# A change to a kernel

A Trainium2 kernel in raw Bass. Each change is traced through the code before it is run; then its result is given, and at the end why.

## The inputs

From the reference program:

~~~python
D_MODEL = 1024
BATCH = 1
SEQ = 512
DEPTH = 2
GRID_W = 64
CTX_LEN = 256
EPS = 1e-6
ROPE_THETA = 10000.0
Q_BLOCK = 128
A_HEADS = 8
A_NOPE = 64
A_ROPE = 32
A_V = 64
A_QK = A_NOPE + A_ROPE
KV_LORA = 256
Q_LORA = 768
A_WIDTH = A_HEADS * A_V
B_HEADS = 4
B_DK = 64
B_DV = 128
B_KW = B_HEADS * B_DK
B_WIDTH = B_HEADS * B_DV
GATE_RANK = 16
GATE_TAU = 16.0
CHUNK = 64
C_HEADS = 16
C_HD = 64
C_WIDTH = C_HEADS * C_HD
WIN_ROWS = 8
WIN_COLS = 16
EVEN_SPLITS = (Q_LORA, KV_LORA, A_ROPE, A_WIDTH, B_KW, B_KW, B_WIDTH, 2 * GATE_RANK, B_WIDTH)
EVEN_IN = sum(EVEN_SPLITS)
ODD_IN = 4 * C_WIDTH
N_EVEN = (DEPTH + 1) // 2
N_ODD = DEPTH // 2
HEAD_DIM = 64
N_HEADS_MOBA = 8
N_HEADS_DIL = 8
N_HEADS_EVEN = N_HEADS_MOBA + N_HEADS_DIL
EVEN_WIDTH = N_HEADS_EVEN * HEAD_DIM
MOBA_BLOCK = 256
MOBA_TOPK = 3
MOBA_Q_CHUNK = 32
DIL_PAIRS = ((128, 1), (512, 4), (2048, 16))
N_HEADS_DIFF = 8
DIFF_HEAD_DIM = 64
DIFF_WIDTH = N_HEADS_DIFF * 2 * DIFF_HEAD_DIM
DIFF_Q_BLOCK = 128
def setup_inputs(seed=0):
    out = dict(first_inputs(seed))
    for name, value in second_inputs(seed + 1).items():
        if name != "x":
            out[name + "_2"] = value
    return out
def setup_inputs(seed=0):
    import zlib
    import numpy as np
    out = dict(_drawn_inputs(seed))
    spreads = {}
    factors = {'norm_g': 2.777,
     'ev_q_norm': 8.0,
     'ev_w_uq': 3.455,
     'ev_kv_norm': 8.0,
     'ev_q_gain': 8.0,
     'ev_k_gain': 8.0,
     'ev_gate_b': 6.049,
     'ev_gla_norm': 5.365,
     'od_q_gain': 8.0,
     'od_k_gain': 8.0,
     'od_rpb': 8.0,
     'even_norm_2': 7.739,
     'odd_lambda_q1_2': 7.984,
     'odd_lambda_k1_2': 5.828,
     'odd_lambda_k2_2': 5.196,
     'odd_subln_2': 3.956,
     'ffn_conv_b_2': 8.0,
     'ffn_norm_2': 3.674}
    for name, (base, spread) in spreads.items():
        noise = np.random.default_rng([zlib.crc32(name.encode()), seed]).standard_normal(out[name].shape)
        drawn = base * np.exp(spread * noise) if base else spread * noise
        out[name] = jnp.asarray(drawn.astype(out[name].dtype))
    for name, factor in factors.items():
        out[name] = (out[name] * factor).astype(out[name].dtype)
    return out
~~~

## The kernel

This version passes the check below. Parts that the changes do not touch are left out, as marked.

~~~python
import math
from contextlib import ExitStack
import numpy as np
# ... lines 4 to 9 stand in the diff
D, L, C = 1024, 512, 256
N = L + C
KC = D // 128
SLOTS, TILE = 8, 1024
D_FF = 2816
FC = D_FF // 128
# ... lines 16 to 25 left out
FIRST_TILE = {}
_at = 0
for _name, _n in STREAM:
    FIRST_TILE[_name] = _at
# ... lines 30 to 33 left out
for _name, _n in [("ada_b", 48), ("norm_g", 16), ("q_norm", 6), ("kv_norm", 2), ("q_gain", 1), ("k_gain", 1),
# ... lines 35 to 37 left out
    _at += _n
# ... lines 39 to 41 left out
for _name, _n in [("ident", 128), ("pair_ones", 128), ("tri", 256), ("strict", 256), ("keep", 256),
                  ("rot_mla", 128), ("rot", 128), ("rope_mla", 1024), ("window", 64)]:
    CON[_name] = _at
    _at += _n
NCON = _at
# ... lines 47 to 53 stand in the diff
            if name not in sems:
                sems[name] = ctx.enter_context(nc.semaphore(name))
            return sems[name]
        top = [0]
# ... lines 58 to 70 stand in the diff
        MG = SB[:, area(32):top[0]].rearrange("p (c s) -> p c s", s=2)
        STAT = SB[:, area(64):top[0]]
# ... lines 73 to 80 stand in the diff
            if isinstance(i, int):
# ... lines 82 to 94 stand in the diff
        KT = view(TMP + 4608, 2, N)
        ATT = view(TMP + 6144, 2, 512)
        ST = view(TMP + 7168, 6, 256)
        OT = view(BIG + GV * N, 4, N)
        def tiles(name, n, body):
            g0 = FIRST_TILE[name]
            head = (-g0) % SLOTS + SLOTS
            for t in range(min(head, n)):
                body(t // 8, t % 8, (g0 + t) // SLOTS, (g0 + t) % SLOTS)
            full = max(0, (n - head) // SLOTS)
            def turn(eng):
                def one(i):
                    for j in range(SLOTS):
                        body(i + (head + j) // 8, (head + j) % 8, i + (g0 + head) // SLOTS, j)
                if full >= 2:
                    with eng.Fori(0, full) as i:
                        one(i)
                elif full == 1:
                    one(0)
                for t in range(head + SLOTS * full, n):
                    body(t // 8, t % 8, (g0 + t) // SLOTS, (g0 + t) % SLOTS)
            return turn
        ev_base = {}
# ... lines 118 to 125 left out
        for name, n, split in [("ev_in", EV_CHUNKS, "both"), ("uq", 8, "both"), ("ukv", 12, "both"), ("ev_out", 8, "dve"),
                               ("od_q", 8, "both"), ("od_kv", 16, "both"), ("od_z", 8, "both"), ("od_out", 8, "dve"),
                               ("e2_in", 24, "both"), ("e2_out", 8, "dve"), ("up0", 44, "dve"), ("down0", 8, "dve"),
                               ("df_in", 24, "both"), ("df_out", 8, "dve"), ("up1", 44, "dve"), ("down1", 8, "dve")]:
# ... lines 130 to 136 left out
        def wait_projected(eng, name):
            a, d = after(name)
            eng.wait_ge(sem("evac_act"), a)
            eng.wait_ge(sem("evac_dve"), d)
# ... lines 141 to 149 left out
        def project_pe(pe, name, n, src, k, ntok, m=128, ready=None):
            a0, d0, split = ev_base[name]
            if a0:
                pe.wait_ge(sem("evac_act"), a0)
            if d0:
                pe.wait_ge(sem("evac_dve"), d0)
            banks = 8 if ntok == L else 4
            def body(q, s, rnd, slot):
                pe.wait_ge(sem(f"w_ready{slot}"), (rnd + 1) * 16)
                if not (isinstance(q, int) and 8 * q + s < banks):
                    if split == "both":
                        cnt = q * 4 + ((s // 2 - 3) if banks == 8 else ((s - 4) // 2 + 1))
                        pe.wait_ge(sem("evac_dve" if s % 2 else "evac_act"), cnt + (d0 if s % 2 else a0))
                    else:
                        pe.wait_ge(sem("evac_dve"), q * 8 + (s + 1 - banks + d0))
                for c in range(k):
                    if ready and isinstance(q, int) and 8 * q + s == 0:
                        pe.wait_ge(sem(ready[0]), ready[1] + c + 1)
                    for b, lo, hi in halves(ntok):
                        bank = s if banks == 8 else 2 * (s % 4) + b
                        last = pe.matmul(PS[0:m, bank, 0:hi - lo], W[:, slot, c * 128:c * 128 + m],
                                         src[:, c, lo:hi], start=(c == 0), stop=(c == k - 1))
                last.then_inc(sem("tile_used"), 1)
            tiles(name, n, body)(pe)
        def modulate(pe, dst, slot):
# ... lines 175 to 177 left out
            last.then_inc(sem("tile_used"), 1)
# ... lines 179 to 193 left out
        def mixed_take(eng, parity, copy, biased):
            def group(t, pair, rnd, slot, ada):
                if pair % 2 != parity:
                    return
                static = isinstance(t, int)
                eng.wait_ge(sem("tile_used"), (16 + 2 * t + 2 if t < 24 else 64 + 5 * (t - 23)) if static else t.used)
                number = t if static else t.number
                first = number + 16 if not static or t < 24 else 40 + 4 * (t - 24)
                for k in range(ada):
# ... lines 203 to 208 stand in the diff
            return PS[0:m, 2 * (s % 4):2 * (s % 4) + 2, :].rearrange("p b n -> p (b n)")[:, 0:N]
        def evac_act(act, name, n, dst, ntok, m=128):
            g0 = FIRST_TILE[name]
            def body(q, s, rnd, slot):
                if s % 2 == 0:
                    act.wait_ge(sem("tile_used"), q * 8 + (g0 + s + 1))
                    act.activation(dst[:, q * 8 + s, 0:ntok], result(s, ntok, m), ACT.Copy)\
                       .then_inc(sem("evac_act"), 1)
            tiles(name, n, body)(act)
        def evac_dve(v, name, n, dst, ntok, m=128):
            g0 = FIRST_TILE[name]
            def body(q, s, rnd, slot):
                if s % 2:
                    v.wait_ge(sem("tile_used"), q * 8 + (g0 + s + 1))
                    v.tensor_copy(dst[:, q * 8 + s, 0:ntok], result(s, ntok, m)).then_inc(sem("evac_dve"), 1)
            tiles(name, n, body)(v)
        def residual_dve(v, name, ntok, gate):
            g0 = FIRST_TILE[name]
            for t in range(8):
                v.wait_ge(sem("tile_used"), g0 + t + 1)
                parts = halves(ntok)
# ... lines 230 to 235 left out
                last.then_inc(sem("evac_dve"), 1)
        norm_no = {}
        def norm(name, chunks):
            if name not in norm_no:
                norm_no[name] = (len(norm_no), sum(c for _, c in norm_no.values()))
                norm_no[name] = (norm_no[name][0], chunks)
            names = list(norm_no)
            i = names.index(name)
            return i, sum(norm_no[x][1] for x in names[:i])
        for _n, _c in [("n_ev", 8), ("n_q", 6), ("n_kv", 2), ("n_od", 8), ("n_e2", 8), ("n_f0", 8),
                       ("n_df", 8), ("n_f1", 8), ("n_fin", 8)]:
            norm(_n, _c)
        def norm_act(act, name, src, sq, chunks, ntok, width, eps, rs, ready):
# ... lines 249 to 251 left out
            for c in range(chunks):
                if not callable(ready):
                    act.wait_ge(sem("evac_dve"), evacuated(ready)[1] + c + 1)
                act.activation(sq[:, c, 0:ntok], src[:, c, 0:ntok], ACT.Square).then_inc(sem("squared"), 1)
            act.wait_ge(sem("summed"), i + 1)
            act.activation(rs, result(0, ntok), ACT.Ln, bias=EPSV[:, eps:eps + 1], scale=1.0 / width).then_inc(sem("rs_log"), 1)
# ... lines 258 to 266 left out
        def norm_dve(v, name, src, dst, chunks, ntok, rs, gain):
            i, c0 = norm(name, chunks)
            v.wait_ge(sem("rs_ready"), i + 1)
            for c in range(chunks):
# ... lines 271 to 273 left out
                last.then_inc(sem("normed"), 1)
        def wait_normed(eng, name):
            i, c0 = norm(name, 0)
            eng.wait_ge(sem("normed"), c0 + norm_no[name][1])
        def shift_act(act, name, layer):
            i, c0 = norm(name, 0)
            for c in range(KC):
                act.wait_ge(sem("normed"), c0 + c + 1)
# ... lines 282 to 285 left out
        class Heads:
            made = []
            normed = rotated = 0
# ... lines 289 to 310 left out
            def pool(self, g):
                def body(i):
                    peeled = isinstance(i, int) and i == 0
                    for j in range(self.ring):
                        x = self.src[:, i * self.ring + j, 0:self.ntok]
                        if self.ones is not None:
                            if not peeled:
                                g.wait_ge(sem("h_summed"), i * self.ring + (self.n0 + j + 1 - self.ring))
                            g.sem_inc(sem("pool_turn"), 1)
                            g.tensor_tensor(self.SQ[:, j, :], x, x, ALU.mult).then_inc(sem("h_squared"), 1)
                    for j in range(self.ring):
                        x = self.src[:, i * self.ring + j, 0:self.ntok]
                        if self.rope:
                            if self.ones is not None:
                                g.wait_ge(sem("h_normed"), i * self.ring + (self.n0 + j + 1))
                            if not peeled:
                                g.wait_ge(sem("h_done"), i * self.ring + (self.r0 + j + 1 - self.ring))
                            g.sem_inc(sem("pool_turn"), 1)
                            g.tensor_tensor(self.T1[:, j, :], x[:, 0:L], self.rope[1], ALU.mult).then_inc(sem("h_cos"), 1)
                self.pairs(g, body)
            def pe(self, pe):
                def body(i):
# ... lines 333 to 351 left out
            def act(self, act):
                if self.ones is None:
                    return
                def body(i):
                    peeled = isinstance(i, int) and i == 0
                    for j in range(self.ring):
                        act.wait_ge(sem("h_summed"), i * self.ring + (self.n0 + j + 1))
                        if not peeled:
                            act.wait_ge(sem("h_normed"), i * self.ring + (self.n0 + j + 1 - self.ring))
                        ps = PS[0:self.parts, 2 * j:2 * j + 2, :].rearrange("p b n -> p (b n)")[:, 0:self.ntok]
                        act.activation(self.RS[:, j, :], ps, ACT.Ln, bias=EPSV[0:self.parts, 0:1],
                                       scale=1.0 / self.width).then_inc(sem("h_log"), 1)
                    for j in range(self.ring):
                        act.wait_ge(sem("h_log"), i * self.ring + (self.n0 + j + 1))
                        act.activation(self.RS[:, j, :], self.RS[:, j, :], ACT.Exp, scale=-0.5).then_inc(sem("h_rs"), 1)
                self.pairs(act, body)
            def dve(self, v):
                def body(i):
# ... lines 370 to 389 left out
            def wait(self, eng):
                if self.rope:
                    eng.wait_ge(sem("h_done"), self.r0 + self.chunks)
                if self.ones is not None:
                    eng.wait_ge(sem("h_normed"), self.n0 + self.chunks)
        class Turn:
# ... lines 396 to 406 left out
            def pe(self, pe):
                for u, unit in enumerate(self.blocks):
                    if u >= 4:
                        k = u - 4
                        if not self.split:
                            pe.wait_ge(sem("turn_dve"), self.d0 + k + 1)
                        elif k % 2:
                            pe.wait_ge(sem("turn_dve"), self.d0 + k // 2 + 1)
                        else:
                            pe.wait_ge(sem("turn_act"), self.a0 + k // 2 + 1)
# ... lines 417 to 419 left out
            def act(self, act, take):
                for u in range(0, len(self.blocks), 2):
                    act.wait_ge(sem("turned"), self.u0 + u + 1)
                    take(act, u, self.ps(u)).then_inc(sem("turn_act"), 1)
            def dve(self, v, take):
                for u in (range(1, len(self.blocks), 2) if self.split else range(len(self.blocks))):
                    v.wait_ge(sem("turned"), self.u0 + u + 1)
                    take(v, u, self.ps(u)).then_inc(sem("turn_dve"), 1)
            def wait(self, eng):
                if self.split:
                    eng.wait_ge(sem("turn_act"), self.a0 + (len(self.blocks) + 1) // 2)
                    eng.wait_ge(sem("turn_dve"), self.d0 + len(self.blocks) // 2)
                else:
                    eng.wait_ge(sem("turn_dve"), self.d0 + len(self.blocks))
        class Attention:
# ... lines 435 to 469 left out
            def lens(self, t):
                lo, hi = self.keys[t]
                return lo, hi, hi - lo
            def pool(self, g):
                def body(i):
                    peeled = isinstance(i, int) and i == 0
                    for a in range(2):
                        if not peeled:
                            g.wait_ge(sem("scored"), self.at(i, 0, 0) + ((a + 1) * self.T - 2 * self.T - 1))
                        if self.h0 or not (peeled and a == 0):
                            g.wait_ge(sem("staged"), i * 2 + (self.h0 + a))
                        if self.prep and not (peeled and a == 0):
                            g.wait_ge(sem("bias_ready"), i * 2 + a)
                        c1 = g.tensor_copy(self.QS[:, a, :], self.q_of(i + self.i0, a))
                        if self.stage_k:
                            c1.then_inc(sem("q_staged"), 1)
                            g.wait_ge(sem("q_staged"), i * 2 + (self.k0 + a + 1))
                            c1 = g.tensor_copy(self.KS[:, a, :], self.k_of(i + self.i0, a))
                        c1.then_inc(sem("staged"), 1)
                        if self.prep:
                            g.wait_ge(sem("staged"), i * 2 + (self.h0 + a + 1))
                            self.prep(g, i, a, peeled, self)
                self.around(g, body)
            def pe(self, pe):
                T, T2 = self.T, 2 * self.T
                def scores(i, s):
                    a, t = divmod(s, T)
                    if t == 0:
                        pe.wait_ge(sem("staged"), i * 2 + (self.h0 + a + 1))
                    if not (isinstance(i, int) and i == 0 and s < 2):
                        pe.wait_ge(sem("masked" if self.bias else "exped"), self.at(i, s, 2) - (self.m_off() if self.bias else 0))
                    lo, hi, n = self.lens(t)
# ... lines 502 to 519 left out
                def values(i, s):
                    a, t = divmod(s, T)
                    lo, hi, n = self.lens(t)
# ... lines 523 to 529 left out
                def body(i):
                    peeled = isinstance(i, int) and i == 0
                    for s in range(T2):
                        scores(i, s)
                        if s >= 1:
                            turns(i, s - 1)
                        elif not peeled:
                            turns(i - 1, T2 - 1)
                        if s >= 2:
                            values(i, s - 2)
                        elif not peeled:
                            values(i - 1, T2 - 2 + s)
# ... lines 542 to 548 left out
            def act(self, act):
                T, T2 = self.T, 2 * self.T
                def exps(i, s):
# ... lines 552 to 554 left out
                    if not (isinstance(i, int) and i == 0 and s < 2):
                        act.wait_ge(sem("p_turned"), self.at(i, s, 2))
                        act.wait_ge(sem("o_out"), self.at(i, s, 4)) if not (isinstance(i, int) and i == 0 and s < 4) else None
# ... lines 558 to 562 left out
                def outs(i, s):
# ... lines 564 to 567 left out
                    act.activation(self.PT[:, s % 2, 0:n],
                                   PS[:, 4:6, :].rearrange("p b n -> p (b n)")[:, 0:n], ACT.Copy).then_inc(sem("p_out"), 1)
                def body(i):
                    peeled = isinstance(i, int) and i == 0
                    for s in range(T2):
                        exps(i, s)
                        if s >= 1:
                            outs(i, s - 1)
                        elif not peeled:
                            outs(i - 1, T2 - 1)
                self.around(act, body, lambda: outs(self.n - 1, T2 - 1))
            def dve(self, v):
                T, T2 = self.T, 2 * self.T
                def maxima(i, s):
# ... lines 582 to 587 left out
                    if self.bias:
                        v.wait_ge(sem("exped"), self.at(i, s, 2)) if not (isinstance(i, int) and i == 0 and s < 2) else None
                        parts = self.bias(v, i, a, t)
# ... lines 591 to 603 left out
                    else:
                        v.tensor_reduce(STAT[:, 16 + s % 2:17 + s % 2], ps[:, 0:n], AX.X, ALU.max).then_inc(sem("max_raw"), 1)
# ... lines 606 to 624 left out
                def body(i):
                    peeled = isinstance(i, int) and i == 0
                    for s in range(T2):
                        maxima(i, s)
                        if s >= 2:
                            normal(i, s - 2)
                        elif not peeled:
                            normal(i - 1, T2 - 2 + s)
# ... lines 633 to 641 left out
        h_gla = Heads(OT, 4, N, normalise=(ONES, lambda c: vec_("gla_norm", c)), width=128, tmp=TMP, ring=4)
        h_q = Heads(QH, 8, N, 96, (ones96, lambda c: vec_("q_gain", 0, 96)), 96, mla, TMP)
# ... lines 644 to 648 left out
        att_mla = Attention(0, 4, lambda i, a: QH[:, i * 2 + a, :], lambda i, a: KH[:, i * 2 + a, :], 96, N, N, KEYS_MLA,
                            96 ** -0.5, V1, 64, cols(64, lambda i, a: i * 2 + a), O1, cols(64, lambda i, a: i * 2 + a), TMP, stage_k=False)
        assert att_mla.end <= TMP + 4608, att_mla.end - TMP
# ... lines 652 to 658 stand in the diff
        h_ok = Heads(KO, 8, N, 128, (pair, lambda c: vec_("od_k_gain")), 64, None, TMO, 4)
        turn_vo = Turn([[VFO[:, 4 * g + c, b * 128:b * 128 + 128] for c in range(4)] for b in range(6) for g in range(2)], 512, True)
        OO = view(TMO, 4, D)
        BIAS = view(BIG + 14336, 2, 1024)
        ZERO = SB[:, BIG + 16384:BIG + 16640]
# ... lines 664 to 677 left out
        def split_place(att, p_at, s_at, ktok, bias):
            w = max(ktok, 512)
            att.P, att.PT = view(p_at, 2, w), view(p_at + 2 * w, 2, w)
            att.QS = view(p_at + 4 * w, 2, att.qtok, att.parts)
            att.KS = view(s_at, 2, ktok, att.parts)
            att.SM = view(s_at + 2 * ktok, 2, w)
        att_od = Attention(0, 8, rows(QO, L), rows(KO, N), 64, L, N, [(0, N)] * 4, 0.125, VTO, 64, cols(64, lambda i, a: i * 2 + a),
                           OO, cols(64, lambda i, a: i * 2 + a), TMO, bias=window_bias, prep=window_prep)
        split_place(att_od, TMO + 4096, BIG + 16704, N, True)
# ... lines 687 to 693 stand in the diff
        ROPE = SB[:, con_at + CON["rope_mla"]:con_at + CON["rope_mla"] + 1024]
        std = (con_("rot", 128), ROPE[:, 0:L], ROPE[:, L:2 * L])
        OFE = view(BIG, 8, L)
# ... lines 697 to 718 left out
        LAMS = SB[:, SE_AT + 2560:SE_AT + 2560 + 256]
        NLAM = STAT[:, 24:25]
        turn_vd, att_df, turn_od = vturn(), causal_attention(0, 8, 0, diff=(MIX, NLAM)), oturn()
        att_od.m0, att_e0.m0, att_e1.m0, att_df.m0 = 0, 64, 96, 128
        att_od.x0, att_mla.r0 = 0, 0
# ... lines 724 to 730 stand in the diff
        def gain_vec(name, off=0):
            aps = [vec_(name, off + c) for c in range(8 if name not in ("q_norm", "kv_norm") else (6 if name == "q_norm" else 2))]
            return lambda c, b: aps[c]
# ... lines 734 to 740 stand in the diff
        @block.sync
        def _(sp):
            sp.dma_start(SB[:, con_at:con_at + NCON], con).then_inc(sem("loaded"), 16)
            sp.dma_start(SB[:, vec_at:vec_at + NVEC], vec).then_inc(sem("loaded"), 16)
            sp.dma_start(COND.rearrange("p (c s) -> p c s", s=2), cond).then_inc(sem("loaded"), 16)
            sp.dma_start(GWB, gate_w).then_inc(sem("loaded"), 16)
            for s in range(SLOTS):
                sp.dma_start(W[:, s, :], weights[s]).then_inc(sem(f"w_ready{s}"), 16)
            sp.dma_start(X[:, :, :], tokens).then_inc(sem("x_in"), 16)
            def weights_until(r0, r1):
                with sp.Fori(r0, r1) as r:
                    for s in range(SLOTS):
                        sp.wait_ge(sem("tile_used"), r * SLOTS + (s + 1 - SLOTS))
                        sp.dma_start(W[:, s, :], weights[r * SLOTS + s]).then_inc(sem(f"w_ready{s}"), 16)
# ... lines 755 to 770 left out
            for g in range(TILES // SLOTS * SLOTS, TILES):
                sp.wait_ge(sem("tile_used"), g + 1 - SLOTS)
                sp.dma_start(W[:, g % SLOTS, :], weights[g]).then_inc(sem(f"w_ready{g % SLOTS}"), 16)
            for c in range(0, KC, 2):
                sp.wait_ge(sem("normed"), norm("n_fin", 0)[1] + c + 2)
                sp.dma_start(out[:, c:c + 2, :], H5[:, c:c + 2, :]).then_inc(sem("stored"), 16)
            sp.wait_ge(sem("stored"), KC // 2 * 16)
        @block.gpsimd
        def _(g):
# ... lines 780 to 802 left out
            g.memset(ZERO, 0.0).then_inc(sem("zero_set"), 1)
# ... lines 804 to 809 stand in the diff
            h_e2.wait(g)
            turn_ve.wait(g)
# ... lines 812 to 822 stand in the diff
            MODP = PS[:, 0, 0:96].rearrange("p (c s) -> p c s", s=2)
            for t in range(16):
                pe.wait_ge(sem(f"w_ready{t % SLOTS}"), (t // SLOTS + 1) * 16)
                modulate(pe, MODP[:, t, :], t % SLOTS)
            pe.wait_ge(sem("ones_set"), 3)
            pe.wait_ge(sem("mod_ready"), 1)
            norm_pe(pe, "n_ev", H, KC, N)
            pe.wait_ge(sem("rs_log"), 1)
            def group(t, pair, rnd, slot, ada):
                for k in range(ada + 1):
                    w = slot + k
                    pe.wait_ge(sem(f"w_ready{w % SLOTS}"), (rnd + w // SLOTS + 1) * 16)
                    if k == 0 and not (isinstance(t, int) and t < 4):
                        pe.wait_ge(sem("evac_dve" if pair % 2 else "evac_act"), t_half(t, pair) - 1)
# ... lines 837 to 845 left out
                    last.then_inc(sem("tile_used"), 1)
# ... lines 847 to 923 left out
            for t in range(3):
                g = FIRST_TILE["ukv"] + t
                a0, d0, _ = ev_base["ukv"]
                pe.wait_ge(sem(f"w_ready{g % SLOTS}"), (g // SLOTS + 1) * 16)
                pe.wait_ge(sem("evac_act"), a0 + 2 * t)
                pe.wait_ge(sem("evac_dve"), d0 + 2 * t)
# ... lines 930 to 936 left out
                last.then_inc(sem("tile_used"), 1)
# ... lines 938 to 950 left out
            pe.wait_ge(sem("evac_dve"), evacuated("ev_out")[1] + 5)
# ... lines 952 to 964 left out
            turn_oo.pe(pe)
# ... lines 966 to 972 stand in the diff
                    pe.wait_ge(sem(f"w_ready{slot}"), (rnd + 1) * 16)
                    for n in range(8):
                        last = pe.matmul(PS[:, n, :], W[:, slot, n * 128:n * 128 + 128], G[:, kc, :], start=start, stop=stop)
                    last.then_inc(sem("tile_used"), 1)
                tiles(f"down{l}", FC - 1, lambda q, s, rnd, slot:
                      down(q * 8 + s, rnd, slot, isinstance(q, int) and 8 * q + s == 0, False))(pe)
                last_g = FIRST_TILE[f"down{l}"] + FC - 1
                down(FC - 1, last_g // SLOTS, last_g % SLOTS, False, True)
# ... lines 981 to 987 stand in the diff
            turn_ve.pe(pe)
# ... lines 989 to 995 left out
            project_pe(pe, "e2_out", 8, OFE, KC, L)
            pe.wait_ge(sem("evac_dve"), evacuated("e2_out")[1] + 2)
# ... lines 998 to 1004 stand in the diff
            turn_vd.pe(pe)
# ... lines 1006 to 1010 left out
            project_pe(pe, "df_out", 8, OFE, KC, L)
            pe.wait_ge(sem("evac_dve"), evacuated("df_out")[1] + 2)
            norm_pe(pe, "n_f1", H5, KC, L)
# ... lines 1014 to 1016 left out
        def _(act):
# ... lines 1018 to 1022 left out
            norm_act(act, "n_ev", X, H, KC, N, D, 0, RS, lambda e: e.wait_ge(sem("mod_ready"), 1))
            shift_act(act, "n_ev", 0)
            mixed_take(act, 0, lambda dst, ps: act.activation(dst, ps, ACT.Copy).then_inc(sem("evac_act"), 1),
# ... lines 1026 to 1054 left out
            norm_act(act, "n_q", QL, QH_SQ, 6, N, 768, 0, RSQ, lambda e: h_gla.wait(e))
            evac_act(act, "uq", 8, QH, N, 96)
            norm_act(act, "n_kv", KVL, KV_SQ, 2, N, 256, 0, RSQ, lambda e: (e.wait_ge(sem("gla_gated"), 1), wait_projected(e, "uq")))
            for t in range(3):
                act.wait_ge(sem("tile_used"), FIRST_TILE["ukv"] + t + 1)
                for u in (0, 2):
                    dst = KH[0:64, 4 * t + u, :] if t < 2 else VF1[:, u, :]
                    act.activation(dst, result(u, N, 64 if t < 2 else 128), ACT.Copy).then_inc(sem("evac_act"), 1)
            for h in range(8):
                act.activation(KH[64:96, h, :], PROJ[64:96, KROPE, :], ACT.Copy).then_inc(sem("krope_in"), 1)
# ... lines 1065 to 1073 left out
            evac_act(act, "od_kv", 16, KVO, N)
            evac_act(act, "od_z", 8, ZO, L)
# ... lines 1076 to 1080 left out
            turn_vo.act(act, lambda e, u, ps: e.activation(VTO[:, u // 2, (u % 2) * 512:(u % 2) * 512 + 512], ps, ACT.Copy))
            turn_vo.wait(act)
            h_ok.wait(act)
# ... lines 1084 to 1090 stand in the diff
                    if isinstance(q, int):
                        w2, bb = vec_("conv_w", (l * 3 + 2) * 44 + 8 * q + s), vec_("conv_b", l * 44 + 8 * q + s)
                    else:
                        w2, bb = vec_("conv_w", q * 8 + ((l * 3 + 2) * 44 + s)), vec_("conv_b", q * 8 + (l * 44 + s))
                    act.activation(ACC[:, s % 4, :], PS[:, s, :], ACT.Identity, bias=bb, scale=w2).then_inc(sem("conv_tap"), 1)
# ... lines 1096 to 1104 stand in the diff
            att_e0.act(act)
            att_e0.wait(act)
            att_e1.act(act)
            turn_oe.act(act, lambda e, u, ps: e.activation(OFE[:, u, :], ps, ACT.Copy))
# ... lines 1109 to 1115 stand in the diff
            turn_vd.wait(act)
            h_df.wait(act)
# ... lines 1118 to 1121 left out
            turn_od.act(act, lambda e, u, ps: e.activation(OFE[:, u, :], ps, ACT.Copy, scale=vec_("subln")))
            norm_act(act, "n_f1", X, H5, KC, L, D, 0, RS[:, 0:L], "df_out")
            ffn_act(1)
            norm_act(act, "n_fin", X, H5, KC, L, D, 0, RS[:, 0:L], "down1")
        @block.vector
        def _(v):
            chain = Chain(v, "dve_chain")
            v.wait_ge(sem("loaded"), 64)
            v.wait_ge(sem("tile_used"), 16)
# ... lines 1131 to 1139 left out
            mixed_take(v, 1, lambda dst, ps: v.tensor_copy(dst, ps).then_inc(sem("evac_dve"), 1),
# ... lines 1141 to 1204 left out
            for t in range(3):
                v.wait_ge(sem("tile_used"), FIRST_TILE["ukv"] + t + 1)
                for u in (1, 3):
                    dst = KH[0:64, 4 * t + u, :] if t < 2 else VF1[:, u, :]
                    v.tensor_copy(dst, result(u, N, 64 if t < 2 else 128)).then_inc(sem("evac_dve"), 1)
# ... lines 1210 to 1231 left out
            def ffn_dve(l):
                def body(q, s, rnd, slot):
                    if isinstance(q, int):
                        w1, w0 = vec_("conv_w", (l * 3 + 1) * 44 + 8 * q + s), vec_("conv_w", l * 3 * 44 + 8 * q + s)
                    else:
                        w1, w0 = vec_("conv_w", q * 8 + ((l * 3 + 1) * 44 + s)), vec_("conv_w", q * 8 + (l * 3 * 44 + s))
                    a = ACC[:, s % 4, :]
                    v.wait_ge(sem("conv_tap"), q * 8 + (44 * l + s + 1))
                    v.scalar_tensor_tensor(a[:, 1:L], PS[:, s, 0:L - 1], w1, a[:, 1:L], ALU.mult, ALU.add)\
                     .then_inc(sem("conv_mid"), 1)
                    v.wait_ge(sem("conv_mid"), q * 8 + (44 * l + s + 1))
                    v.scalar_tensor_tensor(a[:, 2:L], PS[:, s, 0:L - 2], w0, a[:, 2:L], ALU.mult, ALU.add)\
                     .then_inc(sem("evac_dve"), 1)
                    if s % 2:
                        v.wait_ge(sem("evac_dve"), q * 8 + (ev_base[f"up{l}"][1] + s + 1))
                        v.wait_ge(sem("gate_silu"), q * 4 + (FC * l + s // 2 + 1))
                        v.tensor_tensor(G[:, q * 4 + s // 2, :], a, SG[:, (s // 2) % 2, :], ALU.mult).then_inc(sem("acted"), 1)
                tiles(f"up{l}", 2 * FC, body)(v)
                v.wait_ge(sem("tile_used"), FIRST_TILE[f"down{l}"] + FC)
# ... lines 1251 to 1256 stand in the diff
            h_e2.dve(v)
            turn_ve.dve(v, lambda e, u, ps: e.tensor_copy(VTE[:, u // 2, (u % 2) * 512:(u % 2) * 512 + 512], ps))
# ... lines 1259 to 1261 left out
            att_e1.dve(v)
            att_e1.wait(v)
# ... lines 1264 to 1271 stand in the diff
            turn_vd.dve(v, lambda e, u, ps: e.tensor_copy(VTE[:, u // 2, (u % 2) * 512:(u % 2) * 512 + 512], ps))
# ... lines 1273 to 1275 left out
            v.tensor_reduce(STAT[:, 26:28], P2[:, 0:2, :], AX.X, ALU.add).then_inc(sem("lam_dots"), 1)
            v.wait_ge(sem("lam_exp"), 1)
            chain.link(v.tensor_tensor(NLAM, STAT[:, 29:30], STAT[:, 28:29], ALU.subtract))
            chain.link(v.tensor_scalar(NLAM, NLAM, LAMBDA_INIT, None, ALU.subtract))
# ... lines 1280 to 1285 left out
            v.tensor_reduce(STAT[:, 32:64], SQ, AX.X, ALU.add).then_inc(sem("sub_sums"), 1)
            v.wait_ge(sem("sub_rs"), 1)
            v.scalar_tensor_tensor(OV, OV, 1.0 - LAMBDA_INIT, STAT[:, 32:64].unsqueeze(2).broadcast_to([128, 32, 128]), ALU.mult, ALU.mult)\
             .then_inc(sem("sub_normed"), 1)
# ... lines 1290 to 1295 stand in the diff
    con = np.zeros((128, NCON), np.float32)
    i = np.arange(128)
    def put(name, a, off=0):
        con[:a.shape[0], CON[name] + off:CON[name] + off + a.shape[1]] = a
# ... lines 1300 to 1303 left out
    for z, (inc, strict) in enumerate([(m <= l, m > l), (m >= l, m < l)]):
# ... lines 1305 to 1330 left out
    at = 0
# ... lines 1332 to 1342 left out
def kernel(**inputs):
# ... lines 1344 to 1354 left out
    at = np.cumsum([0, 768, 256, 32, 512, 256, 256, 512, 32, 512])
# ... lines 1356 to 1379 left out
    for l in range(2):
        up = a["ffn_w_up_2"][l].reshape(D, 2, FC, 128).transpose(0, 2, 1, 3).reshape(D, 2 * D_FF)
# ... lines 1382 to 1429 left out
~~~

## The check

Each version is built for the chip and then run in the instruction-level simulator with its race detector on. The run must end, and the outputs must be finite and agree with the reference within bounds. A version can fail by a data race, a semaphore race, a deadlock, NaN or inf, wrong values, a read of memory that it has not written, or a refusal by the build. The simulator fills memory that was never written with NaN and refuses most reads of bytes that still belong to an earlier tile.

## Change 1, to the kernel above

~~~diff
--- before.py
+++ after.py
@@ -4,6 +4,7 @@
 import concourse.bass as bass
 from concourse import mybir
 F32 = mybir.dt.float32
+F32R = mybir.dt.float32r
 ACT = mybir.ActivationFunctionType
 ALU = mybir.AluOpType
 AX = mybir.AxisListType
@@ -47,7 +48,14 @@
 def program(nc, tokens, cond, weights, vec, con, gate_w, rpb, late, lam_in, out):
     ctx = ExitStack()
     with ctx:
-        SB = ctx.enter_context(nc.sbuf_tensor("SB", [128, 53184], F32))
+        placed = {}
+        def sbuf(name, words):
+            placed[name] = (nc.sbuf_base + 31) // 32 * 32
+            return ctx.enter_context(nc.sbuf_tensor(name, [128, words], F32))
+        XT = sbuf("XT", KC * N)
+        HT = sbuf("HT", KC * N)
+        WT = sbuf("WT", SLOTS * TILE)
+        SB = sbuf("SB", 53184 - 2 * KC * N - SLOTS * TILE)
         PS = ctx.enter_context(nc.psum_tensor("PS", [128, 8, 512], F32))
         sems = {}
         def sem(name):
@@ -58,13 +66,16 @@
         def area(n):
             top[0] += n
             return top[0] - n
+        def chunked(t, at, chunks, width, parts=128):
+            return t[0:parts, at:at + chunks * width].rearrange("p (c n) -> p c n", c=chunks)
         def view(at, chunks, width, parts=128):
-            return SB[0:parts, at:at + chunks * width].rearrange("p (c n) -> p c n", c=chunks)
-        X = view(area(KC * N), KC, N)
-        h_at = area(KC * N)
-        H = view(h_at, KC, N)
-        H5 = view(h_at, KC, L)
-        W = view(area(SLOTS * TILE), SLOTS, TILE)
+            return chunked(SB, at, chunks, width, parts)
+        def hview(at, chunks, width, parts=128):
+            return chunked(HT, at, chunks, width, parts)
+        X = chunked(XT, 0, KC, N)
+        H = hview(0, KC, N)
+        H5 = hview(0, KC, L)
+        W = chunked(WT, 0, SLOTS, TILE)
         con_at = area(NCON)
         vec_at = area(NVEC)
         MOD = SB[:, area(96):top[0]].rearrange("p (c s) -> p c s", s=2)
@@ -73,8 +84,8 @@
         COND = SB[:, area(16):top[0]]
         ONES = SB[:, area(128):top[0]]
         EPSV = SB[:, area(4):top[0]]
-        BIG = top[0]
-        assert BIG + 28768 <= 53184, BIG
+        BIG = (top[0] + 7) // 8 * 8
+        assert BIG + 28768 <= 53184 - 2 * KC * N - SLOTS * TILE, BIG
         def con_(name, n, off=0, parts=128):
             return SB[0:parts, con_at + CON[name] + off:con_at + CON[name] + off + n]
         def vec_(name, i=0, parts=128):
@@ -82,13 +93,18 @@
                 return SB[0:parts, vec_at + VEC[name] + i:vec_at + VEC[name] + i + 1]
             return SB[0:parts, bass.ds(i + (vec_at + VEC[name]), 1)]
         IDENT = con_("ident", 128)
+        def over(name, tensor, at, shape):
+            return nc.alloc_sbuf_tensor_at(name, shape, F32R, offset=placed[tensor] + 4 * at)
+        H_HI = over("H_HI", "SB", BIG + 15360, [128, KC, L])
+        H_LO = over("H_LO", "HT", 0, [128, KC, L])
+        W_SPLIT = over("W_SPLIT", "SB", BIG + 19456, [128, 2, 2, TILE])
         PROJ = view(BIG, EV_CHUNKS, N)
         TMP = BIG + EV_CHUNKS * N
-        QH = view(h_at, 8, N, 96)
+        QH = hview(0, 8, N, 96)
         KH = view(BIG + GQ * N, 8, N, 96)
         V1 = view(BIG, 6, 512)
-        GLOG = view(h_at, 6, 512)
-        GVT = view(h_at + 3072, 6, 512)
+        GLOG = hview(0, 6, 512)
+        GVT = hview(3072, 6, 512)
         KTM = view(TMP, 6, 256)
         KDEC = view(TMP + 1536, 6, 256)
         QT = view(TMP + 3072, 2, N)
@@ -203,6 +219,63 @@
                     biased(first + k, PS[:, 2 * pair + 1, 256 + 2 * k:258 + 2 * k])
                 copy(PROJ[:, number, :], result(pair, N))
             mixed(eng, group)
+        split_at = {}
+        for _i, (_n, _c) in enumerate([("e2_in", 24), ("up0", 2 * FC), ("df_in", 24), ("up1", 2 * FC)]):
+            split_at[_n] = (_i * KC, 0, _c)
+        _w = 0
+        for _n in split_at:
+            split_at[_n] = (split_at[_n][0], _w, split_at[_n][2])
+            _w += split_at[_n][2]
+        def split_h_act(act, name, normed):
+            h0 = split_at[name][0]
+            for c in range(KC):
+                act.wait_ge(sem("normed"), norm(normed, 0)[1] + c + 1)
+                act.activation(H_HI[:, c, :], H5[:, c, :], ACT.Copy).then_inc(sem("h_hi"), 1)
+        def split_h_dve(v, name):
+            h0 = split_at[name][0]
+            for c in range(KC):
+                v.wait_ge(sem("h_hi"), h0 + c + 1)
+                v.tensor_tensor(H_LO[:, c, :], H5[:, c, :], H_HI[:, c, :].bitcast(F32), ALU.subtract)\
+                 .then_inc(sem("h_lo"), 1)
+        def split_w_act(act, name, take):
+            g0, (h0, w0, n) = FIRST_TILE[name], split_at[name]
+            def body(q, s, rnd, slot):
+                first = isinstance(q, int) and 8 * q + s < 1
+                act.wait_ge(sem(f"w_ready{slot}"), (rnd + 1) * 16)
+                act.wait_ge(sem("tile_used"), q * 8 + (g0 + s - 1))
+                act.activation(W_SPLIT[:, s % 2, 0, :], W[:, slot, :], ACT.Copy).then_inc(sem("w_hi"), 1)
+                if not first:
+                    take(q if s else q - 1, (s - 1) % 8)
+            tiles(name, n, body)(act)
+            take((n - 1) // 8, (n - 1) % 8)
+        def split_w_pool(g, name):
+            h0, w0, n = split_at[name]
+            def body(q, s, rnd, slot):
+                g.wait_ge(sem("w_hi"), q * 8 + (w0 + s + 1))
+                g.tensor_tensor(W_SPLIT[:, s % 2, 1, :], W[:, slot, :], W_SPLIT[:, s % 2, 0, :].bitcast(F32), ALU.subtract)\
+                 .then_inc(sem("w_lo"), 1)
+            tiles(name, n, body)(g)
+        def project_split_pe(pe, name):
+            a0, d0, split = ev_base[name]
+            h0, w0, n = split_at[name]
+            pe.wait_ge(sem("evac_act"), a0)
+            pe.wait_ge(sem("evac_dve"), d0)
+            def body(q, s, rnd, slot):
+                pe.wait_ge(sem("w_lo"), q * 8 + (w0 + s + 1))
+                if not (isinstance(q, int) and q == 0):
+                    if split == "both":
+                        pe.wait_ge(sem("evac_dve" if s % 2 else "evac_act"), q * 4 + (s // 2 - 3 + (d0 if s % 2 else a0)))
+                    else:
+                        pe.wait_ge(sem("evac_dve"), q * 8 + (s - 7 + d0))
+                for c in range(KC):
+                    if isinstance(q, int) and 8 * q + s == 0:
+                        pe.wait_ge(sem("h_lo"), h0 + c + 1)
+                    hi, lo = (W_SPLIT[:, s % 2, k, c * 128:c * 128 + 128] for k in range(2))
+                    pe.matmul(PS[:, s, :], hi, H_HI[:, c, :], start=(c == 0), stop=False)
+                    pe.matmul(PS[:, s, :], hi, H_LO[:, c, :], start=False, stop=False)
+                    last = pe.matmul(PS[:, s, :], lo, H_HI[:, c, :], start=False, stop=(c == KC - 1))
+                last.then_inc(sem("tile_used"), 1)
+            tiles(name, n, body)(pe)
         def result(s, ntok, m=128):
             if ntok == L:
                 return PS[0:m, s, :]
@@ -652,7 +725,7 @@
         turn_o1 = Turn([[O1[:, b, c * 128:c * 128 + 128] for b in range(6)] for c in range(4)], N, False)
         QO, ZO, KO, VFO = view(BIG, 8, L), view(BIG + 4096, 8, L), view(BIG + 8192, 8, N), view(BIG + 14336, 8, N)
         KVO = view(BIG + 8192, 16, N)
-        VTO = view(h_at, 6, D)
+        VTO = hview(0, 6, D)
         TMO = BIG + 20480
         pair = con_("pair_ones", 128)
         h_oq = Heads(QO, 8, L, 128, (pair, lambda c: vec_("od_q_gain")), 64, None, TMO, 4)
@@ -687,7 +760,7 @@
         turn_oo = Turn([[OO[:, b, c * 128:c * 128 + 128] for b in range(4)] for c in range(8)], L, False)
         QKE, VFE = view(BIG, 16, L), view(BIG + 8192, 8, L)
         QKVE = view(BIG, 24, L)
-        VTE = view(h_at, 4, D)
+        VTE = hview(0, 4, D)
         OE = view(BIG + 12288, 4, D)
         PE_AT, SE_AT = BIG + 16384, BIG + 21504
         MASKS = view(BIG + 24576, 2, 1280)
@@ -724,7 +797,7 @@
         G = view(BIG, FC, L)
         ACC = view(BIG + 12288, 4, L)
         SG = view(BIG + 14336, 2, L)
-        RS = SB[:, BIG + 20480:BIG + 20480 + N]
+        RS = SB[:, BIG + 11264:BIG + 11264 + N]
         RSQ = SB[:, TMP + 0:TMP + N]
         def gain_mod(layer):
             return lambda c, b: MG[:, 8 * layer + c, b:b + 1]
@@ -734,7 +807,7 @@
         ready_x0 = lambda e: e.wait_ge(sem("mod_ready"), 1)
         KVL = PROJ[:, KVLAT:KVLAT + 2, :]
         QL = PROJ[:, QLAT:QLAT + 6, :]
-        QH_SQ = view(h_at, 6, N)
+        QH_SQ = hview(0, 6, N)
         KV_SQ = view(BIG + GQ * N, 2, N)
         GWB = SB[0:33, TMP + 5120:TMP + 5632]
         block = ctx.enter_context(nc.Block())
@@ -804,6 +877,7 @@
             g.memset(SB[:, BIG + 16640:BIG + 16641], 8.0).then_inc(sem("zero_set"), 1)
             g.wait_ge(sem("zero_set"), 2)
             att_od.pool(g)
+            split_w_pool(g, "e2_in")
             g.wait_ge(sem("late_in"), 32)
             wait_projected(g, "e2_in")
             h_e2.pool(g)
@@ -812,11 +886,14 @@
             att_e0.pool(g)
             att_e0.wait(g)
             att_e1.pool(g)
+            split_w_pool(g, "up0")
+            split_w_pool(g, "df_in")
             wait_projected(g, "df_in")
             h_df.pool(g)
             h_df.wait(g)
             turn_vd.wait(g)
             att_df.pool(g)
+            split_w_pool(g, "up1")
         @block.tensor
         def _(pe):
             pe.wait_ge(sem("cond_silu"), 1)
@@ -966,7 +1043,7 @@
             turn_oo.wait(pe)
             project_pe(pe, "od_out", 8, QO, KC, L)
             def ffn_pe(l):
-                project_pe(pe, f"up{l}", 2 * FC, H5, KC, L, ready=("normed", norm(f"n_f{l}", 0)[1]))
+                project_split_pe(pe, f"up{l}")
                 pe.wait_ge(sem("acted"), FC * (l + 1))
                 wait_projected(pe, f"up{l}")
                 def down(kc, rnd, slot, start, stop):
@@ -981,7 +1058,7 @@
                 pe.wait_ge(sem("evac_dve"), evacuated(f"down{l}")[1] + 2)
             pe.wait_ge(sem("evac_dve"), evacuated("od_out")[1] + 2)
             norm_pe(pe, "n_e2", H5, KC, L)
-            project_pe(pe, "e2_in", 24, H5, KC, L, ready=("normed", norm("n_e2", 0)[1]))
+            project_split_pe(pe, "e2_in")
             wait_projected(pe, "e2_in")
             h_e2.pe(pe)
             h_e2.wait(pe)
@@ -998,7 +1075,7 @@
             norm_pe(pe, "n_f0", H5, KC, L)
             ffn_pe(0)
             norm_pe(pe, "n_df", H5, KC, L)
-            project_pe(pe, "df_in", 24, H5, KC, L, ready=("normed", norm("n_df", 0)[1]))
+            project_split_pe(pe, "df_in")
             wait_projected(pe, "df_in")
             h_df.pe(pe)
             h_df.wait(pe)
@@ -1084,7 +1161,7 @@
             att_od.act(act)
             def ffn_act(l):
                 g0 = FIRST_TILE[f"up{l}"]
-                def body(q, s, rnd, slot):
+                def body(q, s):
                     act.wait_ge(sem("tile_used"), q * 8 + (g0 + s + 1))
                     if not (isinstance(q, int) and 8 * q + s < 4):
                         act.wait_ge(sem("acted"), q * 4 + ((s - 4) // 2 + 1 + FC * l))
@@ -1096,9 +1173,15 @@
                     if s % 2:
                         act.wait_ge(sem("evac_dve"), q * 8 + (ev_base[f"up{l}"][1] + s))
                         act.activation(SG[:, (s // 2) % 2, :], ACC[:, (s - 1) % 4, :], ACT.Silu).then_inc(sem("gate_silu"), 1)
-                tiles(f"up{l}", 2 * FC, body)(act)
+                split_h_act(act, f"up{l}", f"n_f{l}")
+                split_w_act(act, f"up{l}", body)
+            def take_qkv(q, s, name):
+                if s % 2 == 0:
+                    act.wait_ge(sem("tile_used"), q * 8 + (FIRST_TILE[name] + s + 1))
+                    act.activation(QKVE[:, q * 8 + s, :], PS[:, s, :], ACT.Copy).then_inc(sem("evac_act"), 1)
             norm_act(act, "n_e2", X, H5, KC, L, D, 0, RS[:, 0:L], "od_out")
-            evac_act(act, "e2_in", 24, QKVE, L)
+            split_h_act(act, "e2_in", "n_e2")
+            split_w_act(act, "e2_in", lambda q, s: take_qkv(q, s, "e2_in"))
             turn_ve.act(act, lambda e, u, ps: e.activation(VTE[:, u // 2, (u % 2) * 512:(u % 2) * 512 + 512], ps, ACT.Copy))
             turn_ve.wait(act)
             h_e2.wait(act)
@@ -1109,7 +1192,8 @@
             norm_act(act, "n_f0", X, H5, KC, L, D, 0, RS[:, 0:L], "e2_out")
             ffn_act(0)
             norm_act(act, "n_df", X, H5, KC, L, D, 0, RS[:, 0:L], "down0")
-            evac_act(act, "df_in", 24, QKVE, L)
+            split_h_act(act, "df_in", "n_df")
+            split_w_act(act, "df_in", lambda q, s: take_qkv(q, s, "df_in"))
             turn_vd.act(act, lambda e, u, ps: e.activation(VTE[:, u // 2, (u % 2) * 512:(u % 2) * 512 + 512], ps, ACT.Copy))
             act.wait_ge(sem("lam_dots"), 1)
             act.activation(STAT[:, 28:30], STAT[:, 26:28], ACT.Exp).then_inc(sem("lam_exp"), 1)
@@ -1251,6 +1335,7 @@
                 for n in range(8):
                     v.tensor_tensor(X[:, n, 0:L], PS[:, n, :], X[:, n, 0:L], ALU.add).then_inc(sem("evac_dve"), 1)
             norm_dve(v, "n_e2", X, H5, KC, L, RS[:, 0:L], gain_vec("even_norm"))
+            split_h_dve(v, "e2_in")
             evac_dve(v, "e2_in", 24, QKVE, L)
             v.wait_ge(sem("late_in"), 32)
             wait_projected(v, "e2_in")
@@ -1264,8 +1349,10 @@
             turn_oe.dve(v, lambda e, u, ps: e.tensor_copy(OFE[:, u, :], ps))
             residual_dve(v, "e2_out", L, None)
             norm_dve(v, "n_f0", X, H5, KC, L, RS[:, 0:L], gain_vec("ffn_norm"))
+            split_h_dve(v, "up0")
             ffn_dve(0)
             norm_dve(v, "n_df", X, H5, KC, L, RS[:, 0:L], gain_vec("odd_norm"))
+            split_h_dve(v, "df_in")
             evac_dve(v, "df_in", 24, QKVE, L)
             wait_projected(v, "df_in")
             h_df.dve(v)
@@ -1290,6 +1377,7 @@
             turn_od.dve(v, lambda e, u, ps: e.tensor_scalar(OFE[:, u, :], ps, vec_("subln"), None, ALU.mult))
             residual_dve(v, "df_out", L, None)
             norm_dve(v, "n_f1", X, H5, KC, L, RS[:, 0:L], gain_vec("ffn_norm", 8))
+            split_h_dve(v, "up1")
             ffn_dve(1)
             norm_dve(v, "n_fin", X, H5, KC, L, RS[:, 0:L], gain_vec("final_norm"))
 def _constants():
~~~

### Trace

1. Hunks, in order.
- `F32R` is added.
- One SB tensor becomes XT, HT, WT and a smaller SB. `placed` keeps their byte bases. BIG is rounded to 8 words.
- H_HI aliases SB at BIG+15360..19456, W_SPLIT aliases BIG+19456..23552, and H_LO aliases HT 0..4096. QH, GLOG and GVT move to HT, as VTO, VTE and QH_SQ do further down.
- New helpers bring semaphores h_hi, h_lo, w_hi and w_lo, and read or write H5, W and PSUM banks 0 to 7.
- RS moves from BIG+20480 to BIG+11264.
- Pool gains four `split_w_pool` calls. PE swaps four projections for `project_split_pe`.
- ACT gets `split_h_act` and `split_w_act`, with `ffn_act`'s body or `take_qkv` as `take`. DVE gets `split_h_dve`.

2. Space. XT and HT are 6144 words each and WT is 8192, so SB has 53184-20480 = 32704. The total is again 53184 words, 212736 bytes, under about 208 KiB. The old assert allowed BIG up to 24416 with those 20480 words included, so at most 3936 now. 3936 is a multiple of 8, so rounding up cannot pass it. The new tensors are multiples of 32 bytes, so the rounding in `placed` adds nothing between them. Whether `nc.sbuf_base` and `alloc_sbuf_tensor_at` behave as named is not shown; the Trainium skill does not say.

3. Do the aliases land right? H_HI is 8*512 = 4096 words, ending at 19456. W_SPLIT is 2*2*1024 = 4096, ending at 23552, below BIG+28768. H_LO is laid out exactly as H5, so the in-place subtraction touches the same element for read and write. The bases are multiples of 32 bytes.

4. H split, e2_in, c=0: DVE increments `normed`; ACT waits `norm(...)[1] + c + 1`, reads H5, writes H_HI and increments h_hi; DVE waits h0+1, reads H5 and H_HI, overwrites H5 as H_LO and increments h_lo; PE waits h0+c+1. Can DVE overwrite H5 while ACT reads it? No: h_hi fires on ACT's completion. PE sees H_HI through h_hi then h_lo. h0 is 0, 8, 16, 24, and the calls come in the order e2_in, up0, df_in, up1 on ACT, DVE and PE alike.

5. W split. For tile t, ACT waits `w_ready`, then tile_used of g0+t-1, which means tile t-2 has been consumed, the previous user of buffer t%2. At t=0 this is g0-1 and at t=1 g0, both reachable. At t=9 (q=1, s=1) it is g0+8, so tile 7 is done. s%2 equals t%2 since s is t mod 8, in the loop as well through `(head + j) % 8`. Pool waits w0+t+1 on w_hi, reads W and the high half, and writes the low half. w0 is 0, 24, 68, 92, matching 24, 44, 24 tiles.

6. Pool reads W without a `w_ready` wait. Is that DMA ordered with it? ACT waited for it before w_hi, so yes. Can the next DMA replace the slot early? sync waits tile_used of tile g-8, and PE's tile_used follows its w_lo wait, which follows Pool's and ACT's reads. That closes.

7. The lagged take. At t=1, `take(q if s else q - 1, (s - 1) % 8)` gives (0,0). At t=8 it gives (0,7). In the loop, s=0 and q=i+2 give (i+1,7), a dynamic index as `values(i - 1, ...)` already uses. The last is taken after `tiles`: 23 or 43. Every tile is taken once and in order, so evac_act still gains 12 per 24-tile name.

8. Is there a cycle? ACT splits t, then waits tile_used g0+t for t-1. PE's t-1 needs w_lo of t-1, already split, and the evacuation of t-9. W tile t needs tile t-8 used. ACT's FFN `acted` wait for tile T is (T-4)//2+1, a pair whose silu and conv come earlier; at T=4 it is 1, needing tiles 0 and 1. No cycle there. The gates in lines 755 to 770 of sync are left out.

9. PE's bank waits: at q=1, s=0, `q * 4 + (s // 2 - 3 + ...)` is base+1, tile 0 evacuated; s=1 gives d0+1, tile 1. For FFN, `q * 8 + (s - 7 + d0)` gives d0+1 at t=8. At t=43 it is d0+36, tile 35, the same bank 3. Bank 0 held the norm sum: ACT's Ln reads it before rs_ready, normed, h_hi and h_lo, and PE's first write follows h_lo. One start flag sits on c=0's first product and none inside the other two, so the bank has one open group.

10. Region reuse. H_HI and W_SPLIT overlie att_od's BIAS, ZERO, KS, SM and OO in e2_in. Their ACT writes follow normed n_e2, hence the od_out residual, hence PE after `turn_oo` and the attention. In FFN, G ends at 11264, ACC is 12288..14336, and SG ends at 15360, where H_HI begins. With QKVE ending at 12288 there is no overlap. After e2_in and df_in, `wait_projected` comes before Pool, PE and DVE use the area for heads, so PE has read the splits. VTE over H_LO is written after `turned`, which PE issues after the projection.

11. RS at 11264..11776 (12032 for N). Against G it starts exactly at G's end. Against QKVE it is chunk 22, written by ACT, which waited all of normed in `split_h_act`. n_od writes it after ev_out was consumed (`summed` follows that projection on PE). In n_ev it lies in PROJ chunks 14 and 15; ACT writes PROJ only after `shift_act` waited every `normed`, and DVE's own copies wait on `tile_used` for projections of the shifted H. For n_e2 it lies in KO, staged by Pool before the scores. LAMS at BIG+24064 and MASKS at 24576 are above 23552. Whether Pool writes early in PROJ, in left out lines, cannot be judged.

12. Operand legality and values. Both matmul operands are F32R, made by writes in F32R; the subtractions read the high part through `bitcast(F32)`, with equal element size. Pool touches only SBUF. Dropping lo*lo loses a second-order term only, so the result should be near fp32. The next norm's squares overwrite H_LO only after residual evacuations, and n_fin's store reads H5 after normed.

13. Weighing. No fault is found on the printed lines. The riskiest new access is Pool's read of W and write of W_SPLIT's low half, closed by `pe.wait_ge(sem("w_lo"), q * 8 + (w0 + s + 1))` before tile_used releases slot and buffer. What remains open is the builder's handling of the aliased F32R tensors and the left-out sync and Pool lines. The forecast is a pass.

Verdict before the run: it passes the check (chance of passing: 77 in 100).

### Result

The version passed the check.

## Why change 1 passed

A near version was refused by the build:

~~~text
AssertionError: SBUF tensor H_HI_49 offset=172565 not aligned to 32
  line 1506, in kernel: program(nc, *aps, out)
  line 90, in program: H_HI = over("H_HI", BIG + 15360, [128, KC, L])
  line 89, in over: return nc.alloc_sbuf_tensor_at(name, shape, F32R, offset=base + 4 * at)
~~~

From that version to this one (the hunks that bear on the fault; 4 others are left out):

~~~diff
--- before.py
+++ after.py
@@ -49,6 +49,12 @@
     ctx = ExitStack()
     with ctx:
-        sb_at = nc.sbuf_base
-        SB = ctx.enter_context(nc.sbuf_tensor("SB", [128, 53184], F32))
+        placed = {}
+        def sbuf(name, words):
+            placed[name] = (nc.sbuf_base + 31) // 32 * 32
+            return ctx.enter_context(nc.sbuf_tensor(name, [128, words], F32))
+        XT = sbuf("XT", KC * N)
+        HT = sbuf("HT", KC * N)
+        WT = sbuf("WT", SLOTS * TILE)
+        SB = sbuf("SB", 53184 - 2 * KC * N - SLOTS * TILE)
         PS = ctx.enter_context(nc.psum_tensor("PS", [128, 8, 512], F32))
         sems = {}
@@ -76,6 +85,6 @@
         ONES = SB[:, area(128):top[0]]
         EPSV = SB[:, area(4):top[0]]
-        BIG = top[0]
-        assert BIG + 28768 <= 53184, BIG
+        BIG = (top[0] + 7) // 8 * 8
+        assert BIG + 28768 <= 53184 - 2 * KC * N - SLOTS * TILE, BIG
         def con_(name, n, off=0, parts=128):
             return SB[0:parts, con_at + CON[name] + off:con_at + CON[name] + off + n]
@@ -85,17 +94,16 @@
             return SB[0:parts, bass.ds(i + (vec_at + VEC[name]), 1)]
         IDENT = con_("ident", 128)
-        base = sb_at
-        def over(name, at, shape):
-            return nc.alloc_sbuf_tensor_at(name, shape, F32R, offset=base + 4 * at)
-        H_HI = over("H_HI", BIG + 15360, [128, KC, L])
-        H_LO = over("H_LO", h_at, [128, KC, L])
-        W_SPLIT = over("W_SPLIT", BIG + 19456, [128, 2, 2, TILE])
+        def over(name, tensor, at, shape):
+            return nc.alloc_sbuf_tensor_at(name, shape, F32R, offset=placed[tensor] + 4 * at)
+        H_HI = over("H_HI", "SB", BIG + 15360, [128, KC, L])
+        H_LO = over("H_LO", "HT", 0, [128, KC, L])
+        W_SPLIT = over("W_SPLIT", "SB", BIG + 19456, [128, 2, 2, TILE])
         PROJ = view(BIG, EV_CHUNKS, N)
         TMP = BIG + EV_CHUNKS * N
-        QH = view(h_at, 8, N, 96)
+        QH = hview(0, 8, N, 96)
         KH = view(BIG + GQ * N, 8, N, 96)
         V1 = view(BIG, 6, 512)
-        GLOG = view(h_at, 6, 512)
-        GVT = view(h_at + 3072, 6, 512)
+        GLOG = hview(0, 6, 512)
+        GVT = hview(3072, 6, 512)
         KTM = view(TMP, 6, 256)
         KDEC = view(TMP + 1536, 6, 256)
~~~

The version holds because each F32R alias starts on a 32-byte boundary and on the bytes its F32 views name. `H_LO` overwrites `H5` in place, so a start even 4 bytes later would mix elements.

The near version took the base as `sb_at = nc.sbuf_base`, unrounded, and set `BIG = top[0]`. Its `H_HI` came to `base + 4 * at` = 172565, which is 5392*32 + 21, and the builder stopped at its first alias. Since `4 * at` is a multiple of 4 and 172565 is 1 mod 4, the raw base was itself 1 mod 4. Rounding `BIG` alone could not have cured it. How much of the 21 came from `BIG` cannot be recovered from the printed lines.

Here `placed[name] = (nc.sbuf_base + 31) // 32 * 32` fixes the base and `BIG = (top[0] + 7) // 8 * 8` fixes the offset in SB. 15360 and 19456 words are multiples of 8, and `H_LO` starts at 0 of HT. The tensors ahead of SB are 24576, 24576 and 32768 bytes, all multiples of 32.

The deciding 32-byte rule comes from the message. The Trainium skill's SBUF page asks only for element alignment, 4 bytes for fp32, which an odd address breaks as well. That the rounded base is where the allocator really puts the tensors is likely, since the pass fits it.

On a chip. No chip run of this version is shown, and a pass in the simulator leaves that open.

The trace in hindsight. The forecast was right. Steps 2 and 3 decided it: "The bases are multiples of 32 bytes" is true, with `BIG` a multiple of 8. But they did not name the two rounding lines as the guard, nor ask whether the builder demands 32 bytes; step 13 named the `w_lo` chain as the riskiest access instead. Step 2 left `nc.sbuf_base` and `alloc_sbuf_tensor_at` open; the result settles that the build accepts these offsets. Step 8 left the sync gates open and step 11 whether Pool writes early in PROJ; the passing run shows no failure from either. Step 11's n_ev and n_od orders rested partly on left-out lines.

To carry over. When a change lays a new tensor over an existing one by byte offset, check that the base is the address the allocator really uses, rounding included, and that base plus four times the word offset meets the builder's 32-byte alignment.
